# Hybrid transformer block: differential attention, convolution branch, gated feed-forward, adaptive normalization

A Trainium2 kernel in Tile, and a series of changes to it. Each change is traced through the code, then its result is given.

The kernel runs attention and a convolution branch, projects their joined result in `wo`, and then runs a gated feed-forward on 22 hidden blocks. Matrix products use fp32 operands split into a high and a low part and multiplied three times by `mm3`; the feed-forward further forms seven block products per 2x2 split in `Pair` and `Group`. Large SBUF tiles come from one pool of 32 `s4` slots, half-width scratch from four `t2` buffers, weight blocks from `wb`, `whi` and `wlo`, and hidden blocks wait in the DRAM tiles `gs_d` and `g_d`. Tile places the semaphores; from the end of `run(jobs)` to the last `Group`, `in_order(True, (T, V, A))` also holds three engines to code order.

## The inputs

The reference program's inputs, by name, type and shape:

~~~text
x: float32 [1, 1024, 1024]
c: float32 [1, 1024]
w_ada: float32 [1, 1024, 6144]
b_ada: float32 [1, 6144]
norm1_g: float32 [1, 1024]
norm2_g: float32 [1, 1024]
final_g: float32 [1024]
w_in: float32 [1, 1024, 4608]
lambda_q1: float32 [1, 64]
lambda_k1: float32 [1, 64]
lambda_q2: float32 [1, 64]
lambda_k2: float32 [1, 64]
rel_bias: float32 [32, 4]
attn_sub_g: float32 [1, 128]
w_o_attn: float32 [1, 512, 1024]
conv_w: float32 [1, 31, 512]
conv_b: float32 [1, 512]
conv_ln_g: float32 [1, 512]
conv_ln_b: float32 [1, 512]
w_o_conv: float32 [1, 512, 1024]
b_o_conv: float32 [1, 1024]
w_out: float32 [1, 1024, 1024]
w_ffn_in: float32 [1, 1024, 5632]
w_ffn_out: float32 [1, 2816, 1024]
~~~

## The kernel

This version passes the check below. Parts that the changes do not touch are left out, as marked.

~~~python
import math
from contextlib import ExitStack
from functools import partial
import concourse.bass as bass
import concourse.tile as tile
from concourse import mybir
from concourse.masks import make_identity
from concourse._compat import with_exitstack
F32 = mybir.dt.float32
F32R = mybir.dt.float32r
AF = mybir.ActivationFunctionType
ALU = mybir.AluOpType
AX = mybir.AxisListType
P = 128
S = 1024
D = 1024
KD = D // P
KH = KD // 2
H = 4
DQ = 64
CONV = 31
NCV = 4
DFF = 2816
NFF = DFF // P
EPS = 1e-6
LAM_INIT = 0.8 - 0.6 * math.exp(0.0)
N_BUCKETS = 32
HB = 512
NSLOT = 32
NXS = 7
E2A = 500
NAD = 3
NWV = 2
NXB = 9
WQ = (2, 2)
XA = 2
# ... lines 37 to 41 left out
KS = (5, 6)
QS = (0, 0, 2, 3, 3, 6, 7, 8)
EP = 2
NL = 2
AS = 1
W2 = 6
QL = 1
NCA = 1
NGA = 1
PLAN = [
# ... lines 52 to 56 left out
WL = (2, 5, 9)
ORD = "100"
CG = (2, 4)
CO = (1, 2)
OAD = 2
AG = (0, 0, 0, 1, 0, 0, 1, 0, 1, 0, 0, 0, 2, 1, 0, 1)
WS = 2
OCH = False
WA = (0, 0, 0, 0, 4, 4, 5, 5, 7)
AO = (0, 0, 1, 0, 0, 0, 2, 0)
AW = ((1, 0, 0, 1, 0, 7, 3, 0), (0, 0, 0, 0, 0, 0, 0, 0))
NWB = 10
LEAD = 6
LEAD2 = 4
STR = range(1, 10)
NST = len(STR)
GP = 3
GB = ("A11", "S1", "S2", "S4", "S3", "A12", "A22")
CN = ((4, 0), (5, 0), (5, 1), (6, 0), (7, 0))
A_MAX = 2.0 ** 64 * (1.0 - 2.0 ** -24)
SQ_MAX = 2.0 ** 118 * (1.0 - 2.0 ** -20)
O_BADA = 0
O_N1G = 48
O_N2G = 56
O_FG = 64
O_CB = 72
O_LNG = 76
O_LNB = 80
O_BOC = 84
O_SUBG = 92
O_CW = 93
N_VEC = O_CW + NCV * CONV
@with_exitstack
def tile_hybrid_block(ctx: ExitStack, tc: tile.TileContext, xT, vecs, cvec, lamv, relb, bsel, bmask, jrev,
# ... lines 91 to 93 left out
        def __init__(self):
            self.last = None
# ... lines 96 to 103 left out
        def __init__(self, engine):
            self.engine, self.chain, self.last = engine, None, None
        def __getattr__(self, name):
            return partial(self.run, getattr(self.engine, name))
        def run(self, f, *args, **kw):
            self.last = self.chain(f, *args, **kw) if self.chain else f(*args, **kw)
            return self.last
    V, A, T, G = Engine(nc.vector), Engine(nc.scalar), Engine(nc.tensor), nc.gpsimd
    def in_order(on, engines):
        for e in engines:
            e.chain = Chain() if on else None
    const = ctx.enter_context(tc.tile_pool(name="const", bufs=1))
    wp = ctx.enter_context(tc.tile_pool(name="wp", bufs=2))
    tp = ctx.enter_context(tc.tile_pool(name="tp", bufs=4))
    sp = ctx.enter_context(tc.tile_pool(name="sp", bufs=NSLOT))
    dp = ctx.enter_context(tc.tile_pool(name="dp", bufs=1, space=bass.MemoryType.DRAM))
    def slot(name, dt=F32):
        return sp.tile([P, S], dt, tag="s4", name=name)
    def t2(name, dt=F32):
        return tp.tile([P, HB], dt, tag="t2", name=name)
    def table(name, after):
        with tc.issue_after(after.ins):
            return A.preload_act_table_set(name)
    def ln_exp_table(after):
        return table("natural_log_exp_and_others", after)
    def hf_sl(hf):
        return slice(hf * HB, (hf + 1) * HB)
    def split_hi(dst, src, scale=1.0):
        return A.activation(dst, src, AF.Copy, scale=scale)
    def split(hi, lo, src):
        split_hi(hi, src)
        V.tensor_tensor(out=lo, in0=src, in1=hi.bitcast(F32), op=ALU.subtract)
    def modulate(hi, lo, tmp, x, rstd, scale, shift):
        V.scalar_tensor_tensor(out=tmp, in0=x, scalar=scale, in1=rstd, op0=ALU.mult, op1=ALU.mult)
        A.activation(hi, tmp, AF.Identity, bias=shift)
        V.scalar_tensor_tensor(out=lo, in0=tmp, scalar=shift, in1=hi.bitcast(F32), op0=ALU.add, op1=ALU.subtract)
    class Weights:
        def __init__(self, src, n, name):
            self.src, self.n, self.name = src, n, name
        def load(self):
            self.raw = wp.tile([P, D], F32, tag="wraw", name=f"wr_{self.name}")
            if len(self.src.shape) == 3:
                k = self.src.shape[0]
                nc.sync.dma_start(self.raw[:, :self.n].rearrange("p (a n) -> p a n", a=k),
                                  self.src.rearrange("a p n -> p a n"))
            else:
                nc.sync.dma_start(self.raw[:, :self.n], self.src)
        def high(self):
            self.hi = wp.tile([P, D], F32R, tag="whi", name=f"wh_{self.name}")
            split_hi(self.hi[:, :self.n], self.raw[:, :self.n])
        def low(self):
            self.lo = wp.tile([P, D], F32R, tag="wlo", name=f"wl_{self.name}")
            V.tensor_tensor(out=self.lo[:, :self.n], in0=self.raw[:, :self.n], in1=self.hi.bitcast(F32)[:, :self.n],
                            op=ALU.subtract)
# ... lines 158 to 162 left out
    def load_w(src, n, name):
        return Weights(src, n, name).all()
    def mm3(out, sh, sl, mh, ml, start, stop, **kw):
        T.matmul(out, sh, mh, start=start, stop=False, **kw)
        T.matmul(out, sh, ml, start=False, stop=False, **kw)
        T.matmul(out, sl, mh, start=False, stop=stop, **kw)
# ... lines 169 to 173 left out
    def gemm_half(ps, w, acts, hf):
        gemm_cols(ps, w, acts, hf_sl(hf))
    def sum_squares(st, m, src, n=KD, dve=False, one=False):
        sq = t2("sq")[:, 0:st.shape[-1]]
        if dve:
# ... lines 179 to 189 left out
        return last
    def rstd_from(pss, scale, after=None, new=None):
        if after is not None:
            table("natural_log", after)
        rs = []
        for ps in pss:
            r = (new or t2)("rstd")[:, 0:ps.shape[-1]]
            rs.append(r)
            lns = A.activation(r, ps, AF.Ln, bias=eps, scale=scale)
        with tc.issue_after(lns.ins):
            for r in rs:
                A.activation(r, r, AF.Exp, scale=-0.5)
        return rs
    def col(g, k):
        return cols[:, g * KD + k:g * KD + k + 1]
    def ada_sum(g, k, ch, run=lambda f, *a, **kw: f(*a, **kw)):
        i = g * KD + k
        run(V.tensor_tensor_reduce, out=ch, in0=ch, in1=crow, scale=1.0, scalar=bada[:, i:i + 1], op0=ALU.mult,
            op1=ALU.add, accum_out=col(g, k))
        if g in (1, 4):
            og = (O_N1G if g == 1 else O_N2G) + k
            run(V.tensor_tensor, out=col(g, k), in0=col(g, k), in1=vec[:, og:og + 1], op=ALU.mult)
    ada_todo = [(g, k) for g in (2, 4, 3, 5) for k in range(KD)]
    ada_in = []
    def ada_fetch(pool, tag, bufs=1):
        if len(ada_todo) > KD:
            ch = pool.tile([P, D], F32, tag=tag, name="ada1", bufs=bufs)
            nc.sync.dma_start(ch, w_ada[ada_todo[0]])
            ada_in.append((ada_todo.pop(0), ch, (tag, bufs)))
    def ada_step(pool, n=1, fixed=False):
        for _ in range(n):
            if ada_in:
                (g, k), ch, tag = ada_in.pop(0)
                if fixed:
                    with tc.issue_after(V.last.ins):
                        ada_sum(g, k, ch)
                else:
                    ada_sum(g, k, ch)
                if pool is not None:
                    ada_fetch(pool, *tag)
    def conv_steps(p, n):
# ... lines 231 to 233 left out
        def tap(s):
            return vec[:, cw + CONV - 1 - s:cw + CONV - s]
        for a in range(S - n, -1, -n):
            src = u[p]
            acc = conv_pool[0].tile([P, n], F32, tag=f"cacc{n}", name="cacc", bufs=1)
# ... lines 239 to 261 left out
    GA = 2 * H + 2 * NCV
    vec = const.tile([P, N_VEC], F32, name="vec")
    nc.sync.dma_start(vec, vecs)
    ident = const.tile([P, P], F32, name="ident")
    ones = const.tile([P, P], F32, name="ones")
    G.memset(ones, 1.0)
    make_identity(nc, ident)
    small = const.tile([P, 16], F32, name="small")
# ... lines 270 to 274 left out
    crow = const.tile([P, D], F32, name="crow")
    nc.sync.dma_start(crow[0:1, :], cvec)
    bada = const.tile([P, 6 * KD], F32, name="bada")
# ... lines 278 to 281 left out
    pad = const.tile([P, 16], F32, name="pad")
    G.memset(pad, 0.0)
    cols = const.tile([P, 6 * KD], F32, name="cols")
# ... lines 285 to 291 left out
    psG = ctx.enter_context(tc.tile_pool(name="psG", bufs=2, space=bass.MemoryType.PSUM))
    def bankG(name):
        return psG.tile([P, HB], F32, tag="G", name=name)
    with tc.tile_pool(name="psS", bufs=2, space=bass.MemoryType.PSUM) as psS, \
            tc.tile_pool(name="psT", bufs=2, space=bass.MemoryType.PSUM) as psT:
        def bankT(name):
            return psT.tile([P, HB], F32, tag="T", name=name)
# ... lines 299 to 303 left out
        def make_h(k, hf, xf, rstd):
            hs = hf_sl(hf)
            modulate(hhi[k][:, hs], hlo[k][:, hs], xf, xf, rstd, col(1, k), col(0, k))
        def qk_tiles(h):
            return [q_tiles(h)] + k_tiles(h)
        def q_tiles(h):
            return [slot(f"qp{h}{j}", F32R) for j in range(2)]
# ... lines 311 to 316 left out
        def rows(j):
            return slice(j * DQ, (j + 1) * DQ)
# ... lines 319 to 333 left out
        def evac_v(ps, t):
            for h in range(H):
                split_hi(vf[h][:, t * P:(t + 1) * P], ps[:, h * P:(h + 1) * P])
        with tc.tile_pool(name="st", bufs=2) as st:
            def xtile(k, hf):
                t = st.tile([P, HB], F32, tag="xs", name=f"xs{k}", bufs=NXB)
                nc.sync.dma_start(t, xT[k][:, hf_sl(hf)])
                return t
            def ada_load(k):
                adas.append([])
                for g in range(2):
                    ch = st.tile([P, D], F32, tag="ada", name="adac", bufs=NAD)
                    nc.sync.dma_start(ch, w_ada[g, k])
                    adas[k].append(ch)
            def wv_load(k):
                wr = st.tile([P, D], F32, tag="wvr", name="wvr", bufs=NWV)
# ... lines 350 to 360 left out
            def wqk_load():
                for j in range(2):
                    raw = wp.tile([P, D], F32, tag="wraw", name="wqk")
                    nc.sync.dma_start(raw, w_in[j * H])
                    wqr.append(raw)
            def wqk_split(j):
                hi = wp.tile([P, D], F32R, tag="whi", name="wqkh")
                lo = wp.tile([P, D], F32R, tag="wlo", name="wqkl")
# ... lines 369 to 408 left out
            vps = [psS.tile([P, S], F32, tag="S", name="vacc") for _ in range(2)]
            gps = [bankG("g0q"), bankG("g0k")]
            hs = hf_sl(0)
            def xn(k):
                if k < KD:
                    vec_(V.tensor_tensor, out=xs[k], in0=xs[k], in1=r0, op=ALU.mult)
            def lo0(k):
                vec_(V.tensor_tensor, out=hlo[k][:, hs], in0=xs[k], in1=hhi[k].bitcast(F32)[:, hs], op=ALU.subtract)
# ... lines 417 to 467 left out
            vps = [psS.tile([P, S], F32, tag="S", name="vacc") for _ in range(2)]
# ... lines 469 to 481 left out
        wt = ax.enter_context(tc.tile_pool(name="wt", bufs=8))
        Bw = wt.tile([P, H, 2 * P], F32, name="Bw", tag="Bw", bufs=1)
# ... lines 484 to 503 left out
        brow = dp.tile([H, 384], F32, name="brow")
# ... lines 505 to 516 left out
        class Proj:
            def __init__(self, col, begin, evac):
                self.begin, self.evac = begin, evac
                self.w = Weights(w_in[col], D, f"in{col}")
# ... lines 521 to 531 left out
        def copy_half(ps, t, hf):
            A.activation(t[:, hf_sl(hf)], ps, AF.Copy)
# ... lines 534 to 536 left out
            def begin():
                qks[h] = [q_tiles(h)]
                return qks[h]
            return Proj(h, begin, evac_q)
        def k_proj(h):
            def begin():
                qks[h].extend(k_tiles(h))
                return qks[h]
            return Proj(H + h, begin, evac_k)
        def lin_proj(p):
            def begin():
                u.append(slot(f"u{p}"))
                return u[p]
            return Proj(2 * H + p, begin, copy_half)
        def gate_proj(p):
            def begin():
                gts[p] = wt.tile([P, S], F32, tag="gt", name=f"gt{p}", bufs=1)
                return gts[p]
            return Proj(2 * H + NCV + p, begin, copy_half)
        def ga_proj(m):
            def begin():
                y.append(slot(f"y{m}"))
                return y[m]
# ... lines 560 to 580 left out
        class Softmax:
            def __init__(self, h, i, qk):
                self.h, self.i, self.qk, self.n = h, i, qk, (i + 1) * P
                st = tp.tile([P, 16], F32, tag="mn", name="mn", bufs=4)
# ... lines 585 to 602 left out
            def run(self, j):
                mn, w0 = self.mn, self.w0
                if self.n > HB:
                    ps = psS.tile([P, S], F32, tag="S", name="sc")
                    self.scores(j, ps)
                    V.tensor_reduce(out=mn[:, 2 + j:3 + j], in_=ps[:, 0:w0], axis=AX.X, op=ALU.min)
                    e = wt.tile([P, S], F32, tag="e", name="e", bufs=4)
                    self.softmax(j, ps, e)
                    self.es.append(e)
                elif j == 0:
                    pt = psS.tile([P, S], F32, tag="S", name="sc")
                    et = wt.tile([P, S], F32, tag="e", name="e", bufs=4)
# ... lines 615 to 634 left out
        def turn(jp, t, ws):
# ... lines 636 to 646 left out
            th, tl = (wt.tile([P, n], F32R, tag=f"wt{n}", name=nm, bufs=2 if last else 6) for nm in ("wth", "wtl"))
# ... lines 648 to 662 left out
        class Norm:
            sc = 2.0 ** (10 - 7 - 64)
            def __init__(self, h, hf):
                self.af = aT[h][:, hf_sl(hf)]
            def square(self):
                self.sq = t2("asq")
                A.activation(self.sq, self.af, AF.Square, scale=2.0 ** -5)
# ... lines 670 to 676 left out
            def newton(self):
                V.scalar_tensor_tensor(out=self.sq, in0=self.ps, scalar=heps, in1=self.sq, op0=ALU.add, op1=ALU.mult)
                A.activation(self.sq, self.sq, AF.Copy, bias=1.5, scale=-0.5 * self.sc)
            def scale(self):
                V.tensor_tensor(out=self.r, in0=self.r, in1=self.sq, op=ALU.mult)
                V.scalar_tensor_tensor(out=self.r, in0=self.ps, scalar=SQ_MAX, in1=self.r, op0=ALU.is_lt, op1=ALU.mult)
                V.scalar_tensor_tensor(out=self.af, in0=self.af, scalar=g08, in1=self.r, op0=ALU.mult, op1=ALU.mult)
# ... lines 684 to 712 left out
            def N_(i):
                wf[i] = weights(sm[i].es, sm[i].ls, sm[i].n)
            def T_(jp, *ts):
                for t in ts:
                    tw.setdefault(jp, []).append(turn(jp, t, (wf[2 * jp], wf[2 * jp + 1])))
            def V_(jp):
                av_pair(h, jp, tw[jp], vh, vl)
            def W_(hf):
                split(vh[:, hf_sl(hf)], vl[:, hf_sl(hf)], vf[h][:, hf_sl(hf)])
# ... lines 722 to 746 left out
    with tc.tile_pool(name="ps2", bufs=6, space=bass.MemoryType.PSUM) as ps2, ExitStack() as fxs:
        sxs = ExitStack()
        sx = sxs.enter_context(tc.tile_pool(name="sx", bufs=NXS))
        def xslot(name, dt=F32):
            return sx.tile([P, S], dt, tag="x4", name=name)
        def bank(name):
            return ps2.tile([P, HB], F32, tag="B", name=name)
        conv_pool[0] = sx
        convs.extend(conv_steps(p, S) for p in range(NCA, NCV))
        class ConvNorm:
            def means(self):
                advance(convs, S)
                self.mus = []
                acc = sx.tile([P, S], F32, tag=f"cacc{S}", name="csum", bufs=1)
# ... lines 761 to 800 left out
        def squares():
            cn.squares()
            ada_fetch(sx, f"cacc{S}")
        stages = dict(zip(CN, (cn.means, cn.center, squares, cn.scales, cn.finish)))
        def ga(m, w, low):
            y.append(xslot(f"y{m}"))
            for hf in range(2):
# ... lines 808 to 811 left out
                if hf == 0:
                    low()
                    if m == NGA:
                        split_a(range(AS, H))
        def oa(m0, w, low):
            for i, m in enumerate((m0, m0 + 1)):
                for hf in range(2):
# ... lines 819 to 822 left out
                    if i == 0 and hf == 1:
                        low()
        def gc(m, w, low):
            sgcs.append(slot(f"sgc{m}"))
            for hf in range(2):
# ... lines 828 to 851 left out
        def split_a(hs):
            for h in hs:
                aacts.append((slot(f"ah{h}", F32R), slot(f"al{h}", F32R)))
                split(*aacts[h], aT[h])
        split_a(range(AS))
        def run(jobs):
            for i, (job, m, w) in enumerate(jobs):
# ... lines 859 to 863 left out
                if job == oc and m == 0:
                    in_order(OCH, (T, V))
                job(m, (w.hi, w.lo), low)
        yacts = []
        x1 = []
        h2acts = []
        def oc(m0, w, low):
            for i, m in enumerate((m0, m0 + 1)):
                yh = slot(f"yh{m}", F32R)
                yl = slot(f"yl{m}", F32R)
                yacts.append((yh, yl))
                for hf in range(2):
# ... lines 876 to 882 left out
                    split(yh[:, hs], yl[:, hs], sg)
                    if i == 0 and hf == 1:
                        low()
                ada_step(sx, AO[m], OCH)
        class Norm2:
            def __init__(self, hf):
                self.hs = hf_sl(hf)
                self.one = hf == 0
            def add(self, m):
                self.sq = t2("sq")
                last = A.activation(self.sq, x1[m][:, self.hs], AF.Square)
                if m == 0:
                    self.acc = self.sq
                elif m < KD - 1 or self.one:
                    V.tensor_tensor(out=self.acc, in0=self.acc, in1=self.sq, op=ALU.add)
                if m == KD - 3:
                    self.last = last
            def stat(self):
                st = bankG("st2")
                T.matmul(st, ones, self.acc, start=True, stop=self.one)
                if not self.one:
                    T.matmul(st, ones, self.sq, start=False, stop=True)
                self.r = rstd_from([st], 1.0 / D, self.last, None if self.one else slot)[0]
            def scale(self, m):
                x = x1[m][:, self.hs]
                V.scalar_tensor_tensor(out=x, in0=x, scalar=col(4, m), in1=self.r, op0=ALU.mult, op1=ALU.mult)
            def shift(self, m):
                x = x1[m][:, self.hs]
                A.activation(x, x, AF.Identity, bias=col(3, m))
            def apply(self, m):
                self.scale(m)
                self.shift(m)
        norms = [Norm2(hf) for hf in range(2)]
        x1_d = dp.tile([KD, P, S], F32, name="x1_d")
        g_d = dp.tile([NFF, P, S], F32, name="g_d")
        gs_d = dp.tile([NST * 7, P, S], F32R, name="gs_d")
        acts = {}
        fx, ada_last = [], []
        def fslot(name, dt=F32):
            return fx[0].tile([P, S], dt, tag="raw", name=name, bufs=2)
# ... lines 923 to 926 left out
        def apply0(m):
            norms[0].apply(m)
            act_block("A11" if m < KH else "A12", m % KH, x1[m][:, :HB])
        def wo(i, w, low):
            hf, m = divmod(i, KD)
            hs = hf_sl(hf)
            if i == 0:
                ada_step(None, len(ada_in), OCH)
                sxs.close()
                fx.append(fxs.enter_context(tc.tile_pool(name="fx", bufs=1)))
                for _ in range(2):
                    ada_fetch(fx[0], "raw", 2)
            if hf == 0:
                x1.append(slot(f"x1_{m}"))
                nc.sync.dma_start(x1[m], xT[m])
            low()
            ps = bank("wo")
            gemm_half(ps, w, yacts, hf)
            if i == KD + WS:
                norms[0].stat()
            V.scalar_tensor_tensor(out=x1[m][:, hs], in0=ps, scalar=col(2, m), in1=x1[m][:, hs],
                                   op0=ALU.mult, op1=ALU.add)
            G.dma_start(x1_d[m][:, hs], x1[m][:, hs])
            norms[hf].add(m)
            ada_step(fx[0], AW[hf][m], OCH)
            if hf:
                for j in range(WA[m], WA[m + 1]):
                    apply0(j)
            if i == 2 * KD - 1:
                for j in range(KH - 2):
                    weigh22(j)
            if i == 2 * KD - 2:
                pairs[0].load()
                pairs[1].load()
                for n in range(LEAD):
                    prepare(n)
        class Pair:
            PRODUCTS = (("A11", "B11", "X"), ("S1", "T1", "Z"), ("S2", "T2", "X"), ("S4", "B22", "Z"),
                        ("S3", "T3", "X"), ("A12", "B21", "Y"), ("A22", "T4", "X"))
            n = HB
            def __init__(self, i):
                self.i = i
                self.up = i % 2 == 1
                self.f = i // 2 * 2
                self.w, self.banks, self.kept = {}, {}, {}
            def shape(self, ap):
                return ap
            def raw(self, odd):
                if odd:
                    return fx[0].tile([P, D], F32, tag="raw", name="rawu", bufs=2)
                return wp.tile([P, D], F32, tag="wraw", name="rawg")
            def load(self):
                raw = []
                for n in range(2):
                    raw.append(self.raw(self.up))
                    nc.sync.dma_start(raw[n], w_fi[self.f + n + (NFF if self.up else 0)])
                (b11, b21), (b12, b22) = ((t[:, :HB], t[:, HB:]) for t in raw)
                self.b = dict(B11=b11, B21=b21, B12=b12, B22=b22)
            def source(self, name):
                b, n = self.b, self.n
                if name == "T1":
                    self.t = fx[0].tile([P, S], F32, tag="tt", name="tt", bufs=2)
# ... lines 989 to 992 left out
                return b[name]
            def prepare(self, p):
                self.low(self.high(p))
            def high(self, p):
                name = self.PRODUCTS[p][1]
                src = self.b[name] if name in self.b else self.source(name)
                w = self.w[name] = weight_block()
                split_hi(self.shape(w[:, :self.n]), src)
                return w, src
            def low(self, part, dma=False):
                w, src = part
                n = self.n
                if dma:
                    A.activation(w[:, n:2 * n], w[:, :n].bitcast(F32), AF.Copy, scale=-1.0)
                    G.dma_start(w[:, n:2 * n], src, accum_op=ALU.add)
                    return
                V.tensor_tensor(out=self.shape(w[:, n:2 * n]), in0=src, in1=self.shape(w[:, :n].bitcast(F32)),
                                op=ALU.subtract)
            def blocks(self, name):
                return acts[name]
            def product(self, p, part=None):
                an, bn, x = self.PRODUCTS[p]
                part = part or range(self.n // P)
                if part[0] == 0:
                    self.first = x not in self.banks
                first = self.first
                if first and part[0] == 0:
                    self.banks[x] = bank("f" + x.lower())
                w = self.w[bn]
                for k in part:
                    a = self.blocks(an)[k]
                    ks = slice(k * P, (k + 1) * P)
                    ls = slice(self.n + k * P, self.n + (k + 1) * P)
                    mm3(self.banks[x], w[:, ks], w[:, ls], a[:, :HB], a[:, HB:], first and k == 0,
                        k == self.n // P - 1, skip_group_check=not first)
            def keep(self, name, x):
                self.kept[name] = t2("kept" + name)
                A.activation(self.kept[name], self.banks[x], AF.Copy)
            def out(self, hf, n, x, kept=None):
                sg = hidden[self.f + n] = hidden.get(self.f + n) or slot(f"g{self.f + n}")
                sg, ps = sg[:, hf_sl(hf)], self.banks[x]
# ... lines 1034 to 1043 left out
            def evacuate(self, p):
                if p == 0:
                    self.keep("a", "X")
                elif p == 1:
                    self.keep("c", "Z")
                elif p == 2:
                    self.keep("b", "X")
                elif p == 3:
                    self.out(0, 1, "Z", "b")
                elif p == 4:
                    self.out(1, 1, "X", "c")
                    self.store(1)
                elif p == 5:
                    self.out(0, 0, "Y", "a")
                else:
                    self.out(1, 0, "X")
                    self.store(0)
# ... lines 1061 to 1064 left out
        class Group(Pair):
            n = GP * P
            OUT = ((0, 0, "X"), (1, 1, "Z"), (0, 1, "X"), (0, 1, "Z"), (1, 1, "X"), (0, 0, "Y"), (1, 0, "X"))
            def __init__(self, i):
                super().__init__(i)
                self.g, self.m = i // (KD // 2), i % (KD // 2) * 2
            def shape(self, ap):
                return ap.rearrange("p (a n) -> p a n", n=P)
            def load(self):
                b = []
                for n in range(2):
                    raw = self.raw(self.up)
                    c0 = 2 * P * STR[0] + self.g * 2 * self.n
                    nc.sync.dma_start(raw[:, :2 * self.n], w_fo[self.m + n][:, c0:c0 + 2 * self.n])
                    t = raw[:, :2 * self.n].rearrange("p (a h n) -> p h a n", h=2, n=P)
                    b.append((t[:, 0], t[:, 1]))
                (b11, b21), (b12, b22) = b
                self.b = dict(B11=b11, B21=b21, B12=b12, B22=b22)
            def blocks(self, name):
                return gacts[self.g][name]
            def evacuate(self, p):
                hf, n, x = self.OUT[p]
                t = x1[self.m + n][:, hf_sl(hf)]
                V.scalar_tensor_tensor(out=t, in0=self.banks[x], scalar=col(5, self.m + n), in1=t, op0=ALU.mult,
                                       op1=ALU.add)
        def g_steps(i):
            a11, a21 = (hidden[2 * i][:, hf_sl(hf)] for hf in range(2))
            a12, a22 = (hidden[2 * i + 1][:, hf_sl(hf)] for hf in range(2))
            def step(name, src, x=None, y=None, op=ALU.subtract):
                def f():
                    t = src
                    if x is not None:
                        t = src if src is not None else t2("gs1")
                        V.tensor_tensor(out=t, in0=x, in1=y, op=op)
                    if name in ("A11", "S1", "S4"):
                        b = slot("gst", F32R)
                    else:
                        b = fx[0].tile([P, D], F32R, tag="wb", name="gstw", bufs=NWB - 4)
                    split_hi(b[:, :HB], t)
                    def rest():
                        V.tensor_tensor(out=b[:, HB:], in0=t, in1=b[:, :HB].bitcast(F32), op=ALU.subtract)
                        G.dma_start(gs_d[(i - STR[0]) * 7 + GB.index(name)], b)
                    return rest
                return f
            return [step("A12", a12), step("A22", a22), step("A11", a11), step("S1", None, a21, a22, ALU.add),
                    step("S3", a21, a11, a21), step("S2", a11, a22, a21), step("S4", a12, a12, a11)]
        hidden = {}
        pairs = [Pair(i) for i in range(NFF)]
        order = [(pairs[j], p) for p in (0, 5, 1, 2, 3, 4, 6) for j in range(2)]
        order += [(g, p) for g in pairs[2:] for p in range(7)]
        nblock, nfx = [0], [NWB - 4]
        def weight_block():
            n = nblock[0] % (nfx[0] + 4)
            nblock[0] += 1
            if n < nfx[0]:
                return fx[0].tile([P, D], F32R, tag="wb", name="wb", bufs=NWB - 4)
            return wp.tile([P, D], F32R, tag="whi" if n % 2 else "wlo", name="wbp")
        def prepare(n):
            if n < len(order):
                order[n][0].prepare(order[n][1])
        def both(*ns, dma=False):
            parts = [(order[n][0], order[n][0].high(order[n][1])) for n in ns]
            for g, part in parts:
                g.low(part, dma)
        def staged(*stages):
            for i in range(KH + len(stages) - 1):
                for k, f in enumerate(stages):
                    if 0 <= i - k < KH:
                        f(i - k)
        def new_block(name):
            acts[name] = [None] * KH
        wide, sums1, a22s = [], [], []
        def weigh22(j):
            a22s.append(x1[KH + j][:, HB:])
            A.activation(a22s[j], a22s[j], AF.Copy, scale=col(4, KH + j))
        def weigh1(j):
            if j % 2 == 0:
                wide.append(slot(f"s1_{j}"))
            sums1.append(wide[-1][:, hf_sl(j % 2)])
            V.scalar_tensor_tensor(out=sums1[j], in0=x1[j][:, HB:], scalar=col(4, j), in1=a22s[j], op0=ALU.mult,
                                   op1=ALU.add)
        def scale1(j):
            if j >= KH - 2:
                weigh1(j)
            t = sums1[j]
            V.tensor_tensor(out=t, in0=t, in1=norms[1].r, op=ALU.mult)
            acts["S1"][j] = slot(f"S1_{j}", F32R)
            A.activation(acts["S1"][j][:, :HB], t, AF.Identity, bias=bsum[:, j:j + 1])
        def low1(j):
            t = acts["S1"][j]
            V.scalar_tensor_tensor(out=t[:, HB:], in0=sums1[j], scalar=bsum[:, j:j + 1],
                                   in1=t[:, :HB].bitcast(F32), op0=ALU.add, op1=ALU.subtract)
        def sum2(j):
            t = sums1[j]
            V.scalar_tensor_tensor(out=t, in0=t, scalar=bsum[:, j:j + 1], in1=x1[j][:, :HB], op0=ALU.add,
                                   op1=ALU.subtract)
            high("S2", j, t)
        def sum3(j):
            norms[1].scale(j)
            a21 = x1[j][:, HB:]
            V.scalar_tensor_tensor(out=a21, in0=x1[j][:, :HB], scalar=col(3, j), in1=a21, op0=ALU.subtract,
                                   op1=ALU.subtract)
            high("S3", j, a21)
        def sum22(j):
            t = a22s[j]
            V.tensor_tensor(out=t, in0=t, in1=norms[1].r, op=ALU.mult)
            acts["A22"][j] = slot(f"A22_{j}", F32R)
            A.activation(acts["A22"][j][:, :HB], t, AF.Identity, bias=col(3, KH + j))
        def low22(j):
            t = acts["A22"][j]
            V.scalar_tensor_tensor(out=t[:, HB:], in0=a22s[j], scalar=col(3, KH + j),
                                   in1=t[:, :HB].bitcast(F32), op0=ALU.add, op1=ALU.subtract)
        def high(name, j, src):
            t = acts[name][j] = slot(f"{name}_{j}", F32R)
            split_hi(t[:, :HB], src)
        def low(name, j, src):
            t = acts[name][j]
            V.tensor_tensor(out=t[:, HB:], in0=src, in1=t[:, :HB].bitcast(F32), op=ALU.subtract)
        def sum4(j):
            a12 = x1[KH + j][:, :HB]
            V.tensor_tensor(out=a12, in0=a12, in1=sums1[j], op=ALU.subtract)
            high("S4", j, a12)
        jobs += [(oc, m, Weights(w_oc[m:m + 2], D, f"oc{m}")) for m in range(0, KD, 2)]
        jobs.extend((wo, i, Weights(w_out[i % KD], D, f"wo{i}")) for i in range(2 * KD))
        run(jobs)
        in_order(True, (T, V, A))
        for m in range(WA[KD], KD):
            apply0(m)
        two = pairs[:2]
        V.tensor_tensor(out=bsum, in0=cols[:, 3 * KD:3 * KD + KH], in1=cols[:, 3 * KD + KH:4 * KD], op=ALU.add)
        def products(p):
            for k in range(KH):
                for g in two:
                    g.product(p, (k,))
        def evacuations(p):
            for g in two:
                g.evacuate(p)
        both(6, 7, 8, 9)
        for j in range(KH - 2):
            weigh1(j)
        for t in ("T3", "T4"):
            for g in two:
                g.source(t)
        pairs[2].load()
        pairs[3].load()
        two[0].product(0)
        norms[1].stat()
        for j in range(KH - 2, KH):
            weigh22(j)
        two[1].product(0)
        new_block("S1")
        for g in two:
            g.product(5)
        staged(scale1, low1)
        both(10, 11, dma=True)
        evacuations(0)
        products(1)
        new_block("S2")
        staged(sum2, lambda j: low("S2", j, sums1[j]))
        evacuations(5)
        evacuations(1)
        products(2)
        new_block("S4")
        staged(sum4, lambda j: low("S4", j, x1[KH + j][:, :HB]))
        both(12, 13, dma=True)
        evacuations(2)
        products(3)
        new_block("S3")
        staged(sum3, lambda j: low("S3", j, x1[j][:, HB:]))
        evacuations(3)
        for g in two:
# ... lines 1236 to 1240 left out
        for g in two:
            g.product(6)
        both(14, 15)
        evacuations(6)
        prepare(16)
        nprep = 17
        gacts = {}
        x1 = []
        ORDER = [a for a, b, x in Pair.PRODUCTS]
        wanted = [(g, name, k) for g in range(NST // GP) for name in ORDER for k in range(GP)]
        def fetch_blocks(group, n):
            while n and wanted and wanted[0][0] == group:
                n -= 1
                g, name, k = wanted.pop(0)
                if GP * ORDER.index(name) + k in ((2, 3), (3, 4), (5, 6))[g]:
                    t = fx[0].tile([P, D], F32R, tag="wb", name="gbw", bufs=NWB - 4)
                else:
                    t = slot("gb", F32R)
                nc.gpsimd.dma_start(t, gs_d[(g * GP + k) * 7 + GB.index(name)])
                gacts.setdefault(g, {}).setdefault(name, []).append(t)
        def x1r():
            x1.append(slot(f"x1r{len(x1)}"))
            with tc.issue_after(T.last.ins):
                nc.sync.dma_start(x1[-1], x1_d[len(x1) - 1])
        seq = pairs + [Group(i) for i in range(NST // GP * KD // 2)]
        order += [(g, p) for g in seq[NFF:] for p in range(7)]
        late = []
        for n, (g, p) in enumerate(order):
            if n < 14:
                continue
            i = n // 7
            first = i < NFF
            if p == (1 if first else 3) and i + 2 < len(seq):
                seq[i + 2].load()
            g.product(p)
            if first and g.up and p == 4 and g.i // 2 in STR:
                late = g_steps(g.i // 2)
            lows = []
            for _ in range(2):
                if nprep < len(order) and nprep <= n + (LEAD if n < 16 else LEAD - 1 if nprep < 7 * NFF else LEAD2):
                    nfx[0] = NWB - 6 if nprep < 7 * NFF else 2
                    h = order[nprep][0]
                    lows.append(partial(h.low, h.high(order[nprep][1])))
                    nprep += 1
            if late:
                lows.append(late.pop(0)())
            g.evacuate(p)
            for f in lows:
                f()
            if first:
                if not g.up and p == 5 and ada_todo and g.i >= 4:
                    (c, k), ch = ada_todo.pop(0), slot("ada2")
                    nc.sync.dma_start(ch, w_ada[c, k])
                    ada_last.append((c, k, ch))
                if g.up and p == 2 and ada_last:
                    ada_sum(*ada_last.pop(0))
                if i == NFF - 2 and p == 5:
                    fetch_blocks(0, 4)
                if i == NFF - 1:
                    fetch_blocks(0, GP)
                    if p >= 5:
                        x1r()
            else:
                if p in (3, 5) and len(x1) < KD:
                    x1r()
                if i == NFF + 1 and p < 2:
                    with tc.issue_after(T.last.ins):
                        G.dma_start(g_d[NFF - 2 + p], hidden[NFF - 2 + p])
                if g.m == 2 and p == 0:
                    fetch_blocks(g.g + 1, 7)
                elif g.m == KD - 2:
                    fetch_blocks(g.g + 1, GP)
        in_order(False, (T, V, A))
        def fetch(f):
            raw = slot(f"gl{f}", F32R)
            nc.sync.dma_start(raw.bitcast(F32), g_d[f])
            return raw
        def g_split(f, raw):
            hi = slot(f"gh{f}", F32R)
            split(hi, raw, raw.bitcast(F32))
            return hi, raw
        grp = [f for f in range(NFF) if f // 2 not in STR]
        n = len(grp)
        raws = [fetch(f) for f in grp]
        g_acts = [g_split(f, raw) for f, raw in zip(grp, raws)]
        wl = []
        for q in range(0, KD, S // (n * P)):
            nm = S // (n * P)
            lo = slot("fol", F32R)
            hi = slot("foh", F32R)
            raw = wp.tile([P, D], F32, tag="wraw", name="for")
            for i in range(0, n, 2):
                nc.sync.dma_start(raw.rearrange("p (m c) -> p m c", m=nm)[:, :, i * P:(i + 2) * P],
                                  w_fo[q:q + nm, :, grp[i] * P:(grp[i] + 2) * P].rearrange("m p c -> p m c"))
            split(hi, lo, raw)
            for i in range(nm):
                wl.append((hi[:, i * n * P:(i + 1) * n * P], lo[:, i * n * P:(i + 1) * n * P]))
        parts = (slice(0, HB), slice(HB, HB + HB // 2), slice(HB + HB // 2, S))
        stf, accs, lasts, rest = {}, {}, {}, []
        def fg(m):
            return vec[:, O_FG + m:O_FG + m + 1]
        def weighted(hs, m):
            return hs != parts[-1] or m < KD - 2
        def end(hs, engine):
            sums = rest if hs == parts[-1] else [accs[hs]]
            for i, t in enumerate(sums):
                T.matmul(stf[hs], ones, t, start=(i == 0 and not rest), stop=(i == len(sums) - 1))
            r = rstd_from([stf[hs]], 1.0 / D, lasts[hs], fslot if hs != parts[-1] else None)[0]
            for m in range(KD):
                t = x1[m][:, hs]
                if weighted(hs, m):
                    engine.tensor_tensor(out=t, in0=t, in1=r, op=ALU.mult)
                else:
                    V.scalar_tensor_tensor(out=t, in0=t, scalar=fg(m), in1=r, op0=ALU.mult, op1=ALU.mult)
                (nc.scalar if m % 2 and hs == parts[-1] else nc.sync).dma_start(outT[m][:, hs], t)
        for i, hs in enumerate(parts):
            nt = hs.stop - hs.start
            stf[hs] = bankG("stf")[:, 0:nt]
            one = hs != parts[-1]
            for m in range(KD):
                ps = bank("fo")[:, 0:nt]
                for k, (ah, al) in enumerate(g_acts):
                    ks = slice(k * P, (k + 1) * P)
                    mm3(ps, wl[m][0][:, ks], wl[m][1][:, ks], ah[:, hs], al[:, hs], k == 0, k == n - 1)
                    if not one and m == KD - 1 and k == 1:
                        T.matmul(stf[hs], ones, accs[hs], start=True, stop=False)
                if i and m == EP:
                    end(parts[i - 1], G)
                t = x1[m][:, hs]
                V.scalar_tensor_tensor(out=t, in0=ps, scalar=col(5, m), in1=t, op0=ALU.mult, op1=ALU.add)
                final = KD - 1 if one else KD - NL - 1
                sq = t2("sq")[:, 0:nt] if m else bank("acc")[:, 0:nt]
                if one or m < KD - 1:
                    sqi = A.activation(sq, t, AF.Square)
                else:
                    V.tensor_tensor(out=sq, in0=t, in1=t, op=ALU.mult)
                if m == 0:
                    accs[hs] = sq
                elif one or m < KD - NL:
                    acc = sq if m == final else accs[hs]
                    V.tensor_tensor(out=acc, in0=accs[hs], in1=sq, op=ALU.add)
                    accs[hs] = acc
                else:
                    rest.append(sq)
                if m == (KD - 3 if one else KD - 2):
                    lasts[hs] = sqi
                if weighted(hs, m):
                    A.activation(t, t, AF.Copy, scale=fg(m))
# ... lines 1389 to 1404 left out
def kernel(x, c, w_ada, b_ada, norm1_g, norm2_g, final_g, w_in, lambda_q1, lambda_k1, lambda_q2, lambda_k2,
# ... lines 1406 to 1410 left out
    def slabs(w):
        k, n = w.shape
        return np.ascontiguousarray(np.transpose(w.reshape(k // P, P, n // P, P), (2, 1, 0, 3))).reshape(n // P, P, k)
    def vcol(v):
        return np.transpose(np.reshape(v, (-1, P)))
# ... lines 1416 to 1437 left out
    for n, a in named:
        arrays[f"in_{n}"] = a
        args.append(nc.dram_tensor(f"in_{n}", a.shape, mybir.dt.from_np(a.dtype), kind="ExternalInput").ap())
    out = nc.dram_tensor("out_0_dram", (KD, P, S), F32, kind="ExternalOutput").ap()
# ... lines 1442 to 1447 left out
~~~

## The check

Each version is built for the chip and then run in the instruction-level simulator with its race detector on. The run must end, and the outputs must be finite and agree with the reference within bounds. A version can fail by a data race (a PSUM bank conflict among them), a semaphore race, a deadlock, NaN or inf, wrong values, a read of memory that it has not written, or a refusal by the build. The simulator fills memory that was never written with NaN and refuses most reads of bytes that still belong to an earlier tile. Tile gives a tile its slot at its first write; tiles of one tag take their slots in the order in which the code first writes them, while other ready work may be reordered; a deadlock over slots is found when the kernel is built.

## Change 1, to the kernel above

~~~diff
--- before.py
+++ after.py
@@ -902,7 +902,7 @@
                 T.matmul(st, ones, self.acc, start=True, stop=self.one)
                 if not self.one:
                     T.matmul(st, ones, self.sq, start=False, stop=True)
-                self.r = rstd_from([st], 1.0 / D, self.last, None if self.one else slot)[0]
+                self.r = rstd_from([st], 1.0 / D, self.last)[0]
             def scale(self, m):
                 x = x1[m][:, self.hs]
                 V.scalar_tensor_tensor(out=x, in0=x, scalar=col(4, m), in1=self.r, op0=ALU.mult, op1=ALU.mult)
@@ -940,6 +940,8 @@
                 x1.append(slot(f"x1_{m}"))
                 nc.sync.dma_start(x1[m], xT[m])
             low()
+            if i:
+                ada_step(fx[0], AW[(i - 1) // KD][(i - 1) % KD], OCH)
             ps = bank("wo")
             gemm_half(ps, w, yacts, hf)
             if i == KD + WS:
@@ -948,12 +950,11 @@
                                    op0=ALU.mult, op1=ALU.add)
             G.dma_start(x1_d[m][:, hs], x1[m][:, hs])
             norms[hf].add(m)
-            ada_step(fx[0], AW[hf][m], OCH)
             if hf:
                 for j in range(WA[m], WA[m + 1]):
                     apply0(j)
             if i == 2 * KD - 1:
-                for j in range(KH - 2):
+                for j in range(KH - 1):
                     weigh22(j)
             if i == 2 * KD - 2:
                 pairs[0].load()
@@ -1135,16 +1136,17 @@
             acts[name] = [None] * KH
         wide, sums1, a22s = [], [], []
         def weigh22(j):
-            a22s.append(x1[KH + j][:, HB:])
-            A.activation(a22s[j], a22s[j], AF.Copy, scale=col(4, KH + j))
+            if not wide:
+                wide.extend(slot(f"su{i}") for i in range(KH))
+                for i in range(KH):
+                    sums1.append(wide[i // 2][:, hf_sl(i % 2)])
+                    a22s.append(wide[KH // 2 + i // 2][:, hf_sl(i % 2)])
+            A.activation(a22s[j], x1[KH + j][:, HB:], AF.Copy, scale=col(4, KH + j))
         def weigh1(j):
-            if j % 2 == 0:
-                wide.append(slot(f"s1_{j}"))
-            sums1.append(wide[-1][:, hf_sl(j % 2)])
             V.scalar_tensor_tensor(out=sums1[j], in0=x1[j][:, HB:], scalar=col(4, j), in1=a22s[j], op0=ALU.mult,
                                    op1=ALU.add)
         def scale1(j):
-            if j >= KH - 2:
+            if j == KH - 1:
                 weigh1(j)
             t = sums1[j]
             V.tensor_tensor(out=t, in0=t, in1=norms[1].r, op=ALU.mult)
@@ -1200,7 +1202,7 @@
             for g in two:
                 g.evacuate(p)
         both(6, 7, 8, 9)
-        for j in range(KH - 2):
+        for j in range(KH - 1):
             weigh1(j)
         for t in ("T3", "T4"):
             for g in two:
@@ -1209,14 +1211,13 @@
         pairs[3].load()
         two[0].product(0)
         norms[1].stat()
-        for j in range(KH - 2, KH):
-            weigh22(j)
+        weigh22(KH - 1)
         two[1].product(0)
+        both(10, 11, dma=True)
         new_block("S1")
         for g in two:
             g.product(5)
         staged(scale1, low1)
-        both(10, 11, dma=True)
         evacuations(0)
         products(1)
         new_block("S2")
@@ -1297,9 +1298,10 @@
                 if i == NFF - 2 and p == 5:
                     fetch_blocks(0, 4)
                 if i == NFF - 1:
+                    if p == 0:
+                        x1r()
+                        x1r()
                     fetch_blocks(0, GP)
-                    if p >= 5:
-                        x1r()
             else:
                 if p in (3, 5) and len(x1) < KD:
                     x1r()
~~~

The change puts both `Norm2` results `r` in `t2` buffers, delays each `ada_step` in `wo` by one call, gives `sums1` and `a22s` four `su` slots, and moves `both(10, 11)` and two `x1r` loads earlier. Two things are to be checked: whether the four `t2` buffers cover `norms[1].r` alongside the `kept` tiles without a cyclic wait, and whether the `s4` slots suffice for the `su` tiles.

`tp` has `bufs=4` for tag `t2`, and `in_order(True, (T, V, A))` holds three engines to code order. `norms[1].stat()` now puts `r` in one `t2` buffer. `evacuations(0)` adds two `kepta` tiles, which `evacuations(5)` gives back. `evacuations(1)` adds two `keptc`, making three; `evacuations(2)` asks for two `keptb`, making five.

The first `keptb` takes the fourth buffer and `A` stops at the copy into the second. `keptc` is read by `evacuate` at `p == 4`, after the product on the `S3` blocks, and `high("S3", j, a21)` stands on `A` behind that copy. The first `keptb` is read in `evacuations(3)`, written after the `sum3` stages. `r` is read by `norms[1].scale(j)` up to j = 3, but after j = 1 `V` meets the `S3` low of block 0, which needs `A`. Every holder waits on the stopped copy, so the circle is closed.

`s4` plays no part. `x1`, `A11` and `A12`, `su`, `S1`, `S2` and `hidden[0]` take at most 8+8+4+4+4+1 = 29 of 32; `sum4(1)` frees a `su` tile before the fourth `S4`.

Verdict: it deadlocks.

Result: the version deadlocked.

~~~text
DeadlockException: Deadlock detected!
Tile rawg_5953 (needed by I-5954, InstDMACopy from kernel.py::983) is waiting for a slot of tag 'wraw' of pool 'wp' (bufs=2); all of that tag's slots are held by rawg_5598, rawg_5600.
Tile rawu_6088 (needed by I-6089, InstDMACopy from kernel.py::983) is waiting for a slot of tag 'raw' of pool 'fx' (bufs=2); all of that tag's slots are held by rawu_5602, rawu_5604.
Tile keptb_5796 (needed by I-5797, InstActivation from kernel.py::101) is waiting for a slot of tag 't2' of pool 'tp' (bufs=4); all of that tag's slots are held by keptb_5794, keptc_5742, keptc_5744, rstd_5623.
If the tiles on a line above must be live at the same time, raise bufs= for their tag or give some of them another tag.
  line 1444, in kernel: with tile.TileContext(nc) as tc:
~~~

## Change 2, to the kernel above

~~~diff
--- before.py
+++ after.py
@@ -940,6 +940,8 @@
                 x1.append(slot(f"x1_{m}"))
                 nc.sync.dma_start(x1[m], xT[m])
             low()
+            if i:
+                ada_step(fx[0], AW[(i - 1) // KD][(i - 1) % KD], OCH)
             ps = bank("wo")
             gemm_half(ps, w, yacts, hf)
             if i == KD + WS:
@@ -948,7 +950,6 @@
                                    op0=ALU.mult, op1=ALU.add)
             G.dma_start(x1_d[m][:, hs], x1[m][:, hs])
             norms[hf].add(m)
-            ada_step(fx[0], AW[hf][m], OCH)
             if hf:
                 for j in range(WA[m], WA[m + 1]):
                     apply0(j)
@@ -1260,11 +1261,10 @@
                 gacts.setdefault(g, {}).setdefault(name, []).append(t)
         def x1r():
             x1.append(slot(f"x1r{len(x1)}"))
-            with tc.issue_after(T.last.ins):
-                nc.sync.dma_start(x1[-1], x1_d[len(x1) - 1])
+            nc.sync.dma_start(x1[-1], x1_d[len(x1) - 1])
         seq = pairs + [Group(i) for i in range(NST // GP * KD // 2)]
         order += [(g, p) for g in seq[NFF:] for p in range(7)]
-        late = []
+        late = g_steps(0)
         for n, (g, p) in enumerate(order):
             if n < 14:
                 continue
@@ -1272,21 +1272,19 @@
             first = i < NFF
             if p == (1 if first else 3) and i + 2 < len(seq):
                 seq[i + 2].load()
+            for _ in range(2):
+                if nprep < len(order) and nprep <= n + (LEAD if nprep < 7 * NFF else LEAD2):
+                    nfx[0] = NWB - 4 if nprep < 7 * NFF else 2
+                    prepare(nprep)
+                    nprep += 1
             g.product(p)
-            if first and g.up and p == 4 and g.i // 2 in STR:
-                late = g_steps(g.i // 2)
-            lows = []
-            for _ in range(2):
-                if nprep < len(order) and nprep <= n + (LEAD if n < 16 else LEAD - 1 if nprep < 7 * NFF else LEAD2):
-                    nfx[0] = NWB - 6 if nprep < 7 * NFF else 2
-                    h = order[nprep][0]
-                    lows.append(partial(h.low, h.high(order[nprep][1])))
-                    nprep += 1
-            if late:
-                lows.append(late.pop(0)())
+            if first:
+                if g.up and p == 4 and g.i // 2 < NST:
+                    late = g_steps(g.i // 2)
+                for _ in range(2 if n < 18 else 1):
+                    if late:
+                        late.pop(0)()
             g.evacuate(p)
-            for f in lows:
-                f()
             if first:
                 if not g.up and p == 5 and ada_todo and g.i >= 4:
                     (c, k), ch = ada_todo.pop(0), slot("ada2")
@@ -1294,18 +1292,13 @@
                     ada_last.append((c, k, ch))
                 if g.up and p == 2 and ada_last:
                     ada_sum(*ada_last.pop(0))
-                if i == NFF - 2 and p == 5:
-                    fetch_blocks(0, 4)
                 if i == NFF - 1:
                     fetch_blocks(0, GP)
                     if p >= 5:
                         x1r()
             else:
-                if p in (3, 5) and len(x1) < KD:
+                if i < NFF + 4 and len(x1) < KD:
                     x1r()
-                if i == NFF + 1 and p < 2:
-                    with tc.issue_after(T.last.ins):
-                        G.dma_start(g_d[NFF - 2 + p], hidden[NFF - 2 + p])
                 if g.m == 2 and p == 0:
                     fetch_blocks(g.g + 1, 7)
                 elif g.m == KD - 2:
~~~

The change starts `g_steps` at index 0, calls its steps directly in the loop, prepares weights before each product, and drops the last `g_d` stores and one early `fetch_blocks`. Two things are to be checked: whether every `gs_d` block that `fetch_blocks` reads is written, including the work in `rest`, and whether the indices stored by `g_steps` match those that `STR` gives to `Group.load` and `grp`.

In `step`, `f` forms the block `t`, does `split_hi(b[:, :HB], t)` and returns `rest`. The low half and `G.dma_start(gs_d[(i - STR[0]) * 7 + GB.index(name)], b)` are inside `rest`. The kernel kept that return value in `lows` and called it after `g.evacuate(p)`. The new loop says `late.pop(0)()`, which drops it, so `rest` is never called and none of its stores into `gs_d` is issued.

At `i == NFF - 1`, `fetch_blocks(0, GP)` starts with `wanted[0]`, which is group 0, `A11`, k = 0, and reads `gs_d[0]`. That block was never stored, so the DMA brings the NaN fill towards `gacts` and the products of `Group(0)`.

`STR` is `range(1, 10)`, and `Group.load` takes weights from column `2 * P * STR[0]`, so `gs_d` rows 0 to 62 belong to i = 1 to 9. The new calls use i = 0 to 8: i = 0 gives indices -7 to -1, and no call forms the blocks of i = 9 that rows 56 to 62 should hold. This second fault lies in an index that only `rest` evaluates, so the missing call is met first.

Verdict: it produces NaN or inf.

Result: the version produced NaN or inf.

~~~text
NonfiniteError: gs_d_3194 has 131072 nan elements, 100%
~~~

## Change 3, to the kernel above

~~~diff
--- before.py
+++ after.py
@@ -953,7 +953,7 @@
                 for j in range(WA[m], WA[m + 1]):
                     apply0(j)
             if i == 2 * KD - 1:
-                for j in range(KH - 2):
+                for j in range(KH - 1):
                     weigh22(j)
             if i == 2 * KD - 2:
                 pairs[0].load()
@@ -1135,16 +1135,17 @@
             acts[name] = [None] * KH
         wide, sums1, a22s = [], [], []
         def weigh22(j):
-            a22s.append(x1[KH + j][:, HB:])
-            A.activation(a22s[j], a22s[j], AF.Copy, scale=col(4, KH + j))
+            if not wide:
+                wide.extend(slot(f"su{i}") for i in range(KH))
+                for i in range(KH):
+                    sums1.append(wide[i // 2][:, hf_sl(i % 2)])
+                    a22s.append(wide[KH // 2 + i // 2][:, hf_sl(i % 2)])
+            A.activation(a22s[j], x1[KH + j][:, HB:], AF.Copy, scale=col(4, KH + j))
         def weigh1(j):
-            if j % 2 == 0:
-                wide.append(slot(f"s1_{j}"))
-            sums1.append(wide[-1][:, hf_sl(j % 2)])
             V.scalar_tensor_tensor(out=sums1[j], in0=x1[j][:, HB:], scalar=col(4, j), in1=a22s[j], op0=ALU.mult,
                                    op1=ALU.add)
         def scale1(j):
-            if j >= KH - 2:
+            if j == KH - 1:
                 weigh1(j)
             t = sums1[j]
             V.tensor_tensor(out=t, in0=t, in1=norms[1].r, op=ALU.mult)
@@ -1200,7 +1201,7 @@
             for g in two:
                 g.evacuate(p)
         both(6, 7, 8, 9)
-        for j in range(KH - 2):
+        for j in range(KH - 1):
             weigh1(j)
         for t in ("T3", "T4"):
             for g in two:
@@ -1209,14 +1210,13 @@
         pairs[3].load()
         two[0].product(0)
         norms[1].stat()
-        for j in range(KH - 2, KH):
-            weigh22(j)
+        weigh22(KH - 1)
         two[1].product(0)
+        both(10, 11, dma=True)
         new_block("S1")
         for g in two:
             g.product(5)
         staged(scale1, low1)
-        both(10, 11, dma=True)
         evacuations(0)
         products(1)
         new_block("S2")
~~~

The change gives `sums1` and `a22s` four `su` slots of their own, weighs one more block early, and issues `both(10, 11, dma=True)` before product 5. Two things are to be checked: whether the `s4` slots suffice for the `su` tiles beside `x1`, `norms[1].r` and `acts`, and whether the blocks that `weight_block` reuses for `both(10, 11)` are released by products that do not wait on them.

After the last `gemm_half` the sixteen `yh` and `yl` tiles have no reader left. `x1` takes 8 slots, the `A11` and `A12` blocks at most 8, `su` 4, `norms[1].r` 1, `S1` and `S2` 8, and `hidden[0]` 1: 30 of 32. Two `S4` tiles fill the pool. Before the third, `sum4(1)` is the last read of `wide[0]`, and the low stage of block 0 is the last read of `x1[4]`, whose upper half is no longer needed because `a22s` has its own tile. Both come earlier in code, and after the `S4` stages 28 slots are held, so `S3` fits in the other four. The `S3` lows then free `x1[0]` to `x1[3]`; `hidden[1]` and three `A22` tiles take these, and `low22(1)`, before `sum22(3)`, is the last read of `wide[2]`, whose slot serves the fourth.

`nfx[0]` is 6, so `weight_block` cycles through ten. Blocks 0 to 5 went to `wb`, and 6 to 9 to `wlo` and `whi`; blocks 10 and 11 fall on the `wb` buffers of `order[0]` and `order[1]`. Their readers are `two[0].product(0)` and `two[1].product(0)`, written before `both(10, 11, dma=True)`. Those products need `A11` blocks, `B11` weights and, between them, the `stat` matmuls, all written earlier on every ordered engine. `A` therefore waits only on older work.

Verdict: it passes the check.

Result: the version passed the check.

## Change 4, on top of change 3

~~~diff
--- before.py
+++ after.py
@@ -902,7 +902,7 @@
                 T.matmul(st, ones, self.acc, start=True, stop=self.one)
                 if not self.one:
                     T.matmul(st, ones, self.sq, start=False, stop=True)
-                self.r = rstd_from([st], 1.0 / D, self.last, None if self.one else slot)[0]
+                self.r = rstd_from([st], 1.0 / D, self.last)[0]
             def scale(self, m):
                 x = x1[m][:, self.hs]
                 V.scalar_tensor_tensor(out=x, in0=x, scalar=col(4, m), in1=self.r, op0=ALU.mult, op1=ALU.mult)
@@ -1210,13 +1210,14 @@
         pairs[3].load()
         two[0].product(0)
         norms[1].stat()
-        weigh22(KH - 1)
+        for j in range(KH - 2, KH):
+            weigh22(j)
         two[1].product(0)
-        both(10, 11, dma=True)
         new_block("S1")
         for g in two:
             g.product(5)
         staged(scale1, low1)
+        both(10, 11, dma=True)
         evacuations(0)
         products(1)
         new_block("S2")
~~~

The change takes `norms[1].r` from `t2` instead of `slot`, calls `weigh22` for the last two blocks after `norms[1].stat()`, and moves `both(10, 11, dma=True)` back behind `staged(scale1, low1)`. Two things are to be checked: whether the repeated `weigh22(KH - 2)` leaves `a22s` correct, and whether the four `t2` buffers hold `norms[1].r` and the `kept` tiles without a cyclic wait among the ordered engines.

`a22s[2]` is the first half of `wide[3]`, and the body of `if not wide` runs only once, so the second `weigh22(2)` creates no tile. It copies `x1[6][:, HB:]` times `col(4, 6)` again. The source stays as `wo` left it: `apply0` writes the other half, and `sum3` scales only blocks 0 to 3. The rewrite follows the read in `weigh1(2)` and puts back the same values, so `a22s` is correct.

`tp` gives `t2` four buffers, and `r` now takes one from `norms[1].stat()` on. The two `kepta` come and go by `evacuations(5)`. Two `keptc` and the first `keptb` make four, and the second `keptb` of `evacuations(2)` finds none, so `A` stops there.

`r` cannot leave before `norms[1].scale(3)` in `sum3`, and `sum22` reads it too. `V`, in code order, first meets the `S3` low of block 0, which needs `high("S3", j, a21)` on `A`, behind the stopped copy. `keptc` leaves after the product on `S3`, which needs that same `A` work. The first `keptb` leaves in `evacuations(3)`, written after the `sum3` stages. All four holders depend on the copy that waits for one of them: a deadlock.

Verdict: it deadlocks.

Result: the version deadlocked.

~~~text
DeadlockException: Deadlock detected!
Tile rawg_5954 (needed by I-5955, InstDMACopy from kernel.py::982) is waiting for a slot of tag 'wraw' of pool 'wp' (bufs=2); all of that tag's slots are held by rawg_5598, rawg_5600.
Tile rawu_6089 (needed by I-6090, InstDMACopy from kernel.py::982) is waiting for a slot of tag 'raw' of pool 'fx' (bufs=2); all of that tag's slots are held by rawu_5602, rawu_5604.
Tile keptb_5797 (needed by I-5798, InstActivation from kernel.py::101) is waiting for a slot of tag 't2' of pool 'tp' (bufs=4); all of that tag's slots are held by keptb_5795, keptc_5743, keptc_5745, rstd_5623.
If the tiles on a line above must be live at the same time, raise bufs= for their tag or give some of them another tag.
  line 1443, in kernel: with tile.TileContext(nc) as tc:
~~~

## Change 5, to the kernel above

~~~diff
--- before.py
+++ after.py
@@ -940,6 +940,8 @@
                 x1.append(slot(f"x1_{m}"))
                 nc.sync.dma_start(x1[m], xT[m])
             low()
+            if i:
+                ada_step(fx[0], AW[(i - 1) // KD][(i - 1) % KD], OCH)
             ps = bank("wo")
             gemm_half(ps, w, yacts, hf)
             if i == KD + WS:
@@ -948,7 +950,6 @@
                                    op0=ALU.mult, op1=ALU.add)
             G.dma_start(x1_d[m][:, hs], x1[m][:, hs])
             norms[hf].add(m)
-            ada_step(fx[0], AW[hf][m], OCH)
             if hf:
                 for j in range(WA[m], WA[m + 1]):
                     apply0(j)
@@ -1297,9 +1298,10 @@
                 if i == NFF - 2 and p == 5:
                     fetch_blocks(0, 4)
                 if i == NFF - 1:
-                    fetch_blocks(0, GP)
-                    if p >= 5:
+                    if p == 0:
                         x1r()
+                        x1r()
+                    fetch_blocks(0, GP if p else 1)
             else:
                 if p in (3, 5) and len(x1) < KD:
                     x1r()
~~~

The change runs each `ada_step` of `wo` in the following call, issues the first two `x1r` loads at `p == 0` of the last pair, and fetches one block there instead of `GP`. Two things are to be checked: whether every column of `cols` is complete before `wo` and `apply0` read it, and whether the `s4` slots for `x1r` and `fetch_blocks` come free without a cyclic wait.

`AW[0]` is `(1, 0, 0, 1, 0, 7, 3, 0)` and `AW[1]` is all zero. A step moves from behind `norms[hf].add(m)` in one call to behind `low()` in the next. Both positions lie after the `col(2, m)` read of the first call and before that of the second, and the printed lines between them read no column while `hf` is 0. The last three steps run at i = 7; the first `apply0` comes at i = 11, since `WA[3]` is 0 and `WA[4]` is 4. The only entry never reached, `AW[1][7]`, is 0. Every column is complete for its readers.

Group 0 has 21 blocks, four fetched already, so the last pair asks for 17 `s4` blocks and two `x1r` tiles: 19. Its products are the last reads of `S1`, `S2`, `S4`, `S3` and `A22`, which release 20 slots, because `Group.blocks` uses `gacts`. They need none of the 19: `hidden[20]` and `hidden[21]` have slots from the pair before, and the seven `late` steps ended there. Behind `x1r` on the sync queue comes `seq[23].load()`, which is `Group(1)`. The waits run one way, and all 21 blocks are fetched by p = 6.

Verdict: it passes the check.

Result: the version passed the check.

## Change 6, on top of change 3

~~~diff
--- before.py
+++ after.py
@@ -940,6 +940,8 @@
                 x1.append(slot(f"x1_{m}"))
                 nc.sync.dma_start(x1[m], xT[m])
             low()
+            if i:
+                ada_step(fx[0], AW[(i - 1) // KD][(i - 1) % KD], OCH)
             ps = bank("wo")
             gemm_half(ps, w, yacts, hf)
             if i == KD + WS:
@@ -948,7 +950,6 @@
                                    op0=ALU.mult, op1=ALU.add)
             G.dma_start(x1_d[m][:, hs], x1[m][:, hs])
             norms[hf].add(m)
-            ada_step(fx[0], AW[hf][m], OCH)
             if hf:
                 for j in range(WA[m], WA[m + 1]):
                     apply0(j)
@@ -1297,9 +1298,10 @@
                 if i == NFF - 2 and p == 5:
                     fetch_blocks(0, 4)
                 if i == NFF - 1:
+                    if p == 0:
+                        x1r()
+                        x1r()
                     fetch_blocks(0, GP)
-                    if p >= 5:
-                        x1r()
             else:
                 if p in (3, 5) and len(x1) < KD:
                     x1r()
~~~

The change runs each `ada_step` of `wo` in the following call and issues the first two `x1r` loads at `p == 0` of the last pair, ahead of `fetch_blocks(0, GP)`. Two things are to be checked: whether the `s4` slots for two `x1r` tiles and `GP` blocks come free without a cyclic wait, and whether every column of `cols` is complete before `wo`, `apply0` and `weigh22` read it.

At `p == 0` of the last pair, the code asks for two `x1r` tiles and three blocks, five `s4` tiles after `g.product(0)`. `fetch_blocks(0, 4)` has taken four of group 0's 21 blocks, including both `wb` ones, so the whole pair asks for 2 + 17 = 19 slots. `product` p = 1, 2, 3, 4 and 6 of this pair make the last reads of `S1`, `S2`, `S4`, `S3` and `A22`, twenty `s4` tiles. A block that finds no slot waits at most for one of these products. They do not wait for it: the first readers of `x1r` and `gacts` are in `Group(0)`, and `out` reuses `hidden[20]` and `hidden[21]` from the pair before. The next load on the sync queue, `seq[23].load()`, is for `Group(1)`.

`AW[0]` sums to 12 and its last nonzero entry is at m = 6, so the delayed steps end in call i = 7. Each still lies between the `col(2, m)` reads of two successive calls. `apply0` first reads columns at i = 11 and `weigh22` at i = 15, and `AW[1]`, whose last entry is skipped, is all zero. The columns are complete.

Verdict: it passes the check.

Result: the version passed the check.
